# Hybrid layer: index-selected attention, mLSTM branch, and convolutional gated feed-forward

A Trainium2 kernel in Tile, and a series of changes to it. Each change is traced through the code, then its result is given.

The kernel normalizes 512 tokens in four blocks of 128 and projects them through `w_in`. It combines an attention branch over selected keys with an mLSTM branch through `w_out`, then runs a gated feed-forward. For the projections, each fp32 operand is split into a high and a low F32R part, and TensorE accumulates three products per term in PSUM banks of the tags "mm", "lg", "tp" and "av". `merge` interleaves a main list of matmul steps with lists of side steps, while `take`, `split_to` and `load_to` stream and split weights ahead of use. The down projection is computed as seven block products into four bank pairs, which `add` and, for the last sums, `final` fold into `x`; `final` and `store` then apply the last normalization and write the output. Tracked accesses and tile slots order the engines.

## The inputs

The reference program's inputs, by name, type and shape:

~~~text
x: float32 [1, 512, 1024]
norm_mix: float32 [1, 1024]
w_in: float32 [1, 1024, 3664]
mlstm_conv_w: float32 [1, 4, 512]
mlstm_conv_b: float32 [1, 512]
i_bias: float32 [1, 4]
f_bias: float32 [1, 4]
mlstm_norm: float32 [1, 512]
idx_k_norm: float32 [1, 64]
rel_bias: float32 [32, 8]
w_out: float32 [1, 1024, 1024]
norm_ffn: float32 [1, 1024]
w_up: float32 [1, 1024, 5632]
ffn_conv_w: float32 [1, 3, 5632]
ffn_conv_b: float32 [1, 5632]
w_down: float32 [1, 2816, 1024]
norm_final: float32 [1024]
~~~

## The kernel

This version passes the check below. Parts that the changes do not touch are left out, as marked.

~~~python
from collections import deque
from contextlib import ExitStack
import numpy as np
import concourse.bass as bass
import concourse.tile as tile
from concourse import mybir
from concourse._compat import with_exitstack
F32 = mybir.dt.float32
F32R = mybir.dt.float32r
BF = mybir.dt.bfloat16
AF = mybir.ActivationFunctionType
OP = mybir.AluOpType
S, D, DFF, NB = 512, 1024, 2816, 4
EPS = 1e-6
BIG = 1.0e30
MASKED = -2.0e38
TAKEN = -3.0e38
def bcast_rows(ap, n, p=128, off=0):
    return bass.AP(tensor=ap.tensor, offset=ap.offset + off, ap=[[0, p], [1, n]])
def merge(main, *sides, later=None):
    order = [((i + 0.5) / len(main), 0, i, f) for i, f in enumerate(main)]
    for n, (a, b, steps) in enumerate(sides):
        cost = [getattr(f, "cost", 1.0) for f in steps]
        at = np.cumsum(cost) - 0.5 * np.array(cost)
        order += [(a + (b - a) * at[i] / sum(cost), n + 1, i, f) for i, f in enumerate(steps)]
    for _, _, _, f in sorted(order, key=lambda z: z[:3]):
        g = later.popleft() if later else None
        f()
        if g:
            g()
@with_exitstack
def hybrid_layer(ctx: ExitStack, tc: tile.TileContext, a, out):
    nc = tc.nc
    ctx.enter_context(tc.manual_schedule())
    consts = ctx.enter_context(tc.tile_pool(name="consts", bufs=1))
    wp = ctx.enter_context(tc.tile_pool(name="weights", bufs=2))
    big = ctx.enter_context(tc.tile_pool(name="big", bufs=1))
    small = ctx.enter_context(tc.tile_pool(name="small", bufs=2))
    ps = ctx.enter_context(tc.tile_pool(name="ps", bufs=2, space=bass.MemoryType.PSUM))
    dram = ctx.enter_context(tc.tile_pool(name="dram", bufs=1, space=bass.MemoryType.DRAM))
    small.tile([128, 40], F32, name="pad", bufs=1)
    att = ExitStack()
    ap = att.enter_context(tc.tile_pool(name="att", bufs=1))
    def bank(tag):
        return ps.tile([128, 512], F32, name="bank_" + tag, tag=tag, bufs={"mm": 2, "lg": 3, "tp": 2, "av": 1}[tag])
    mm_tags = ["mm"]
    def mm_bank():
        mm_tags.append(mm_tags.pop(0))
        return bank(mm_tags[-1])
    raws, subs, nload, nsplit, first_down = [], [], [0], [0], []
    def add_raw(pieces, cuts, place=None):
        raws.append([pieces, place])
        for view, shape in cuts:
            subs.append([len(raws) - 1, view, shape, None])
    def load_to(n):
        while nload[0] < min(n, len(raws)):
            i = nload[0]
            raw = raws[i][1]
            if callable(raw):
                raws[i][1] = raw = raw()
            elif raw is None:
                raws[i][1] = raw = wp.tile([128, 2048], F32, name="raw", tag="raw", bufs=2)
            for dst, src in raws[i][0](raw):
                nc.sync.dma_start(dst, src)
            nload[0] += 1
    later = deque()
    def merged(main, *sides):
        merge(main, *sides, later=later)
        while later:
            later.popleft()()
    def split_to(n):
        while nsplit[0] < min(n, len(subs)):
            split_next()
    def split_soon(n):
        for i in range(nsplit[0], min(n, len(subs))):
            later.append(lambda i=i: split_to(i + 1))
    def split_next():
        i = nsplit[0]
# ... lines 79 to 82 left out
        hi = wp.tile([128, 1024], F32R, name="whi", tag="whi", bufs=4)
        lo = wp.tile([128, 1024], F32R, name="wlo", tag="wlo", bufs=4)
        hv = hi[:, :cnt].rearrange("p (a b) -> p a b", a=shape[0])
        lv = lo[:, :cnt].rearrange("p (a b) -> p a b", a=shape[0])
        split(hv, lv, src, nc.gpsimd if i in on_pool else None)
        subs[i][3] = (hv, lv)
        nsplit[0] += 1
        if i + 1 < len(subs) and subs[i + 1][0] != r:
            load_to(r + (5 if i + 1 >= first_down[0] else 3))
    def split(hv, lv, src, eng=None):
        nc.scalar.activation(hv, src, AF.Copy)
        (eng or nc.vector).tensor_tensor(lv, src, hv.bitcast(F32), OP.subtract)
    def cols(w, ncol, c0, width=256):
        def pieces(raw):
            dst = raw[:, :8 * width].rearrange("p (k c) -> p k c", k=8)
            src = bass.AP(tensor=w.tensor, offset=w.offset + c0, ap=[[ncol, 128], [128 * ncol, 8], [1, width]])
            return [(dst, src)]
        return pieces
    def fm_cut(j, width=256):
        return (lambda raw: raw[:, :8 * width].rearrange("p (k c) -> p k c", k=8)[:, :, j * 128:(j + 1) * 128], (8, 128))
    def tm_cut(j):
        return (lambda raw: raw.rearrange("p (k c) -> p k c", k=8)[:, 4 * j:4 * j + 4, :], (4, 256))
    def row_cut(j):
        return (lambda raw: raw[:, j * 1024:(j + 1) * 1024].rearrange("p (a b) -> p a b", a=2), (2, 512))
    def rows(w, k0):
        v = w.rearrange("o (k p) c -> (o k) p c", p=128)
        return lambda raw: [(raw.rearrange("p (k c) -> p k c", k=2), v[k0:k0 + 2].rearrange("k p c -> p k c"))]
    w_in, DIN, NF = a["w_in"], 3664, DFF // 128
    def first_pieces(raw):
        own = ((0, 2568, 256), (256, 3592, 72), (328, 1536, 8))
        def piece(c, c0, n, k0, k1):
            return raw[:, k0:k1, c:c + n], bass.AP(tensor=w_in.tensor, offset=w_in.offset + c0 + k0 * 128 * DIN,
                                                   ap=[[DIN, 128], [128 * DIN, k1 - k0], [1, n]])
        return [piece(c, c0, n, 0, 3) for c, c0, n in own] + [(x[1], x_in[1])] + [piece(0, 2568, 256, 3, 6)] + [
            piece(c, c0, n, 3, 8) for c, c0, n in own[1:]] + [piece(0, 2568, 256, 6, 8)]
    first_raw = ap.tile([128, 8, 336], F32, name="first_raw", tag="T", bufs=1)
    add_raw(first_pieces, [(lambda raw, k=k, n=n: raw[:, k:k + n, :], (n, 336)) for k, n in ((0, 3), (3, 3), (6, 2))],
            first_raw)
    for c0 in (3080, 3336):
        add_raw(cols(w_in, DIN, c0), [fm_cut(0), fm_cut(1)])
    for c0 in (1544, 1800, 2056, 2312):
        add_raw(cols(w_in, DIN, c0), [fm_cut(0), fm_cut(1)])
    add_raw(cols(w_in, DIN, 2824), [tm_cut(0), tm_cut(1)])
    for c0 in (0, 256):
        add_raw(cols(w_in, DIN, c0), [fm_cut(0), fm_cut(1)])
    for c0 in (512, 768, 1024, 1280):
        add_raw(cols(w_in, DIN, c0), [tm_cut(0), tm_cut(1)])
    for k0 in (4, 6, 0, 2):
        add_raw(rows(a["w_out"], k0), [row_cut(0), row_cut(1)])
    for c2 in range(NF // 2):
        raws.append([cols(a["w_up"], 2 * DFF, c2 * 256), None])
        raws.append([cols(a["w_up"], 2 * DFF, DFF + c2 * 256), None])
        for j in range(2):
            for r in (len(raws) - 2, len(raws) - 1):
                subs.append([r, *fm_cut(j), None])
    HF = NF // 2
    cut2 = [(k, min(2, HF - k)) for k in range(0, HF, 2)]
    tq = [dram.tile([128, 4, n, 512], F32, name=f"tq{j}") for j, (k, n) in enumerate(cut2)]
    wd = a["w_down"].rearrange("o (k p) c -> (o k) p c", p=128)
    halfbufs = []
    def half_place(i):
        def f():
            if i % 4 in (0, 2) and i < 4:
                halfbufs.append(wp.tile([128, 2048], F32, name="raw", tag="raw", bufs=2))
            return halfbufs[i % 4 // 2][:, i % 2 * 1024:(i % 2 + 1) * 1024]
        return f
    first_down.append(len(subs))
    for i, (q, f2, d2) in enumerate(((None, 0, 0), (None, 1, 0), (3, 0, 0), (0, 0, 0), (1, 0, 0), (None, 1, 1), (2, 0, 0))):
        for j, (k, n) in enumerate(cut2):
            src = (tq[j][:, q] if q is not None else
                   wd[f2 * HF + k:f2 * HF + k + n, :, d2 * 512:(d2 + 1) * 512].rearrange("k p c -> p k c"))
            view = lambda raw, n=n: raw[:, :n * 512].rearrange("p (k c) -> p k c", k=n)
            add_raw(lambda raw, view=view, src=src: [(view(raw), src)], [(view, (n, 512))], half_place(6 * i + j))
    sub_i, look = [0], [2]
    on_pool = set(range(6, 25)) | {35,37,39}
    def take(n=1):
        i = sub_i[0]
        sub_i[0] += n
        split_to(i + n)
        split_soon(i + n + min(look[0], 4 - n))
        return [subs[j][3] for j in range(i, i + n)]
    def mm3(ps_, lh, ll, rh, rl, first, last):
        nc.tensor.matmul(ps_, lh, rh, start=first, stop=False)
        nc.tensor.matmul(ps_, lh, rl, start=False, stop=False)
        nc.tensor.matmul(ps_, ll, rh, start=False, stop=last)
    def fm_steps(act, evac, cols_=128, tok=((0, 512),)):
        st = {}
        def open_():
            (st["w"],) = take()
            st["ps"] = mm_bank()[:cols_, :]
        def part(t0, t1, k0, k1):
            wh, wl = st["w"]
            for k in range(k0, k1):
                mm3(st["ps"][:, t0:t1], wh[:, k, :], wl[:, k, :], act[0][:, k, t0:t1], act[1][:, k, t0:t1],
                    k == 0, k == 7)
# ... lines 178 to 186 left out
        return steps
    def tm_steps(act, evac):
        st = {}
        steps = []
        def part(t, j):
            if t == 0 and j == 0:
                st["w"] = take(2)
            if j == 0:
                st["ps"] = mm_bank()[:, :256]
            sl = slice(t * 128, (t + 1) * 128)
            wh, wl = st["w"][j]
            for i in range(4):
                k = 4 * j + i
                ah, al = act[0][:, k, sl], act[1][:, k, sl]
                nc.tensor.matmul(st["ps"], ah, wh[:, i, :], start=(k == 0), stop=False)
                nc.tensor.matmul(st["ps"], al, wh[:, i, :], start=False, stop=False)
                nc.tensor.matmul(st["ps"], ah, wl[:, i, :], start=False, stop=(k == 7))
            if j == 1:
                evac(t, st["ps"])
        for t in range(NB):
            for j in range(2):
                steps.append(lambda t=t, j=j: part(t, j))
        return steps
    x_in = a["x"].rearrange("b (t p) d -> (b t) p d", p=128)
    x = [big.tile([128, D], F32, name=f"x{t}") for t in range(NB)]
    early = big.tile([128, 8 * S], F32, name="early", tag="B0")
    qv = big.tile([128, 8, S], F32, name="qv", tag="B1")
# ... lines 214 to 221 left out
    cw = consts.tile([128, 5, 4], F32)
    fw = consts.tile([128, 4, 44], F32)
    gate_b = consts.tile([128, 2, 4], F32)
    gidx = consts.tile([128, 64], F32)
    gml = big.tile([128, 512], F32, name="gml", tag="gain0")
    cds = big.tile([64, 512], F32R, name="cds", tag="gain1")
# ... lines 228 to 237 left out
    ones = consts.tile([128, 128], F32)
    nc.vector.memset(ones, 1.0)
    ident = consts.tile([128, 128], F32)
# ... lines 241 to 243 left out
    mhalf = consts.tile([128, 8], F32)
# ... lines 245 to 248 left out
    def gains(row):
        g = [big.tile([128, 512], F32, name="gain", tag=f"gain{i}") for i in range(2)]
        for i in range(2):
            nc.gpsimd.dma_start(g[i], bcast_rows(row, 512, off=i * 512))
        return g
    def rsqrt_mean(dst, ss, n):
        w = ss.shape[-1]
        nc.gpsimd.tensor_scalar(dst, ss, 1.0 / n, EPS, op0=OP.mult, op1=OP.add)
        nc.gpsimd.tensor_tensor(dst, dst, mhalf[:, :w], OP.pow)
    def to_features(src, hv, lv, t):
        for half in range(2):
            pt = bank("tp")
            for j in range(4):
                c = half * 4 + j
                nc.tensor.transpose(pt[:, j * 128:(j + 1) * 128], src[:, c * 128:(c + 1) * 128], ident)
            sl = slice(t * 128, (t + 1) * 128)
            split(hv[:, half * 4:half * 4 + 4, sl], lv[:, half * 4:half * 4 + 4, sl],
                  pt.rearrange("p (j c) -> p j c", j=4))
    hh = ap.tile([128, 8, S], F32R, name="hh", tag="A", bufs=2)
    hl = ap.tile([128, 8, S], F32R, name="hl", tag="A", bufs=2)
# ... lines 269 to 272 left out
    mq = ap.tile([128, 2, S], F32, name="mq")
    mk = ap.tile([128, 2, S], F32, name="mk")
    def norm_sq(t):
        ss = small.tile([128, 1], F32, name="ss", bufs=4)
        rs_in[t] = r = small.tile([128, 1], F32, name="r", bufs=4)
# ... lines 278 to 282 left out
        s2 = small.tile([128, 1], F32, name="ss", bufs=4)
# ... lines 284 to 288 left out
    def norm_stt(t):
        xn = xns[t] = ap.tile([128, D], F32, name="xn", tag="w5k", bufs=2)
        for hf in range(2):
            cs = slice(hf * 512, (hf + 1) * 512)
            nc.vector.scalar_tensor_tensor(xn[:, cs], x[t][:, cs], rs_in[t], pgm[hf], op0=OP.mult, op1=OP.mult)
    H = (hh, hl)
    iqS = ap.tile([128, 8, 384], F32R, name="iqS", tag="T", bufs=1)
    def to_iq(c):
        def evac(pz):
            for h, a_, b_ in ((2 * c, slice(0, 64), slice(64, 128)), (2 * c + 1, slice(64, 128), slice(0, 64))):
                nc.scalar.activation(iqS[a_, h, :], pz[a_, 128:], AF.Copy)
                nc.vector.tensor_tensor(iqS[b_, h, :], pz[a_, 128:], iqS[a_, h, :].bitcast(F32), OP.subtract)
        return evac
    misc = ap.tile([128, NB, 80], F32, name="misc")
# ... lines 303 to 338 left out
    tri_u = consts.tile([128, 128], F32)
    tri_l = consts.tile([128, 128], F32)
    identb = consts.tile([128, 128], BF)
    causal = consts.tile([128, 128], BF)
    skew = dram.tile([8, 640], F32, name="skew")
# ... lines 344 to 354 left out
    def params_bias():
        rrow = early[64:72, 0:640]
        for c0, c1 in ((0, 512), (512, 640)):
            pr = bank("tp")
            nc.tensor.matmul(pr[:8, :c1 - c0], rbs, oh[:, c0:c1], start=True, stop=True)
            nc.vector.tensor_copy(rrow[:, c0:c1], pr[:8, :c1 - c0])
        nc.gpsimd.dma_start(skew, rrow)
    bias = {}
    def params_bias2():
        bias["T"] = T = ap.tile([128, 8, 512], F32, name="T", tag="T", bufs=1)
        nc.gpsimd.dma_start(T, bass.AP(tensor=skew.tensor, offset=skew.offset, ap=[[1, 128], [640, 8], [1, 512]]))
    def backwards(v):
        (p, _), (step, n) = v.ap
        return bass.AP(tensor=v.tensor, offset=v.offset + (n - 1) * step, ap=[[p, 128], [-step, n]])
    def params_conv():
        pc = bank("tp")
        nc.tensor.transpose(pc[:, :20], crow, ident[:20, :20])
        nc.vector.tensor_copy(cw.rearrange("p a b -> p (a b)"), pc[:, :20])
        pf = bank("tp")
        for j in range(4):
            nc.tensor.transpose(pf[:, j * 44:(j + 1) * 44], frow[:, j, :], ident[:44, :44])
        nc.vector.tensor_copy(fw.rearrange("p a b -> p (a b)"), pf[:, :176])
    ikn = ap.tile([128, NB, 128], F32, name="ikn", tag="wB", bufs=3)
    ikh = ap.tile([128, S], F32R, name="ikh", tag="Q", bufs=2)
    ikl = ap.tile([128, S], F32R, name="ikl", tag="Q", bufs=2)
    iw = ap.tile([128, NB, 8], F32, name="iw")
    def misc_a():
        ssk = small.tile([128, NB], F32, name="ssk")
        for t in range(NB):
            nc.scalar.activation(ikn[:, t, :64], misc[:, t, :64], AF.Square, accum_out=ssk[:, t:t + 1])
        rk = small.tile([128, NB], F32, name="rk")
        rsqrt_mean(rk, ssk, 64)
        nc.vector.tensor_scalar(iw, misc[:, :, 64:72], float(np.float32(8 ** -0.5)), None, op0=OP.mult)
        for t in range(NB):
            for d in range(2):
                nc.vector.scalar_tensor_tensor(ikn[:, t, d * 64:(d + 1) * 64], misc[:, t, :64], rk[:, t:t + 1], gidx,
                                               op0=OP.mult, op1=OP.mult)
    def misc_b():
        pk = bank("tp")
        for t in range(NB):
            nc.tensor.transpose(pk[:, t * 128:(t + 1) * 128], ikn[:, t, :], ident)
        split(ikh, ikl, pk)
    score = {t: ap.tile([128, (t + 1) * 128], F32, name=f"score{t}") for t in range(1, NB)}
    def idx_steps():
        items = [(t, h) for h in range(8) for t in range(1, NB)]
        st = {}
        def step(i):
# ... lines 402 to 408 left out
            if 0 <= i - 1 < len(items):
                t, h = items[i - 1]
                w = (t + 1) * 128
                rl = ap.tile([128, 512], F32, name="rl", tag="wA", bufs=3)
# ... lines 413 to 426 left out
    keep = {t: ap.tile([128, (t + 1) * 128], BF, name=f"keep{t}") for t in range(1, NB)}
    def top_steps(t):
# ... lines 429 to 431 left out
        def largest():
            m8[0] = small.tile([128, 8], F32, name="m8")
            nc.vector.max(m8[0], acc)
        def strike():
            nc.vector.match_replace(acc, m8[0], acc, TAKEN)
        def fin():
            nc.vector.tensor_scalar(keep[t][:, :w], acc, TAKEN, -BIG, op0=OP.not_equal, op1=OP.mult)
        return [largest, strike] * 16 + [fin]
    ig = ap.tile([128, NB, 4], F32, name="ig")
    lf = ap.tile([128, NB, 4], F32, name="lf")
    gs = ap.tile([128, NB, 4], F32, name="gs")
    rc = ap.tile([128, 4, NB, 4], F32, name="rc")
    pick = ap.tile([64, 4], F32R, name="pick")
    em = ap.tile([128, NB, 4], F32, name="em")
    G = {}
    rowsp = []
    def flat(v):
        return v.rearrange("p t h -> p (t h)")
    def gate_1():
# ... lines 451 to 453 left out
        G["fp"], G["ey"], G["u1"], G["lu"], G["ru"] = (small.tile([128, NB, 4], F32, name=n)
# ... lines 455 to 460 left out
    def gate_2():
        u1, ey, lu, ru = G["u1"], G["ey"], G["lu"], G["ru"]
        nc.vector.tensor_scalar(u1, ey, 1.0, None, op0=OP.add)
        nc.scalar.activation(lu, u1, AF.Ln)
        nc.vector.reciprocal(ru, u1)
        nc.vector.tensor_scalar(u1, u1, -1.0, None, op0=OP.add)
        nc.vector.tensor_tensor(ey, ey, u1, OP.subtract)
        nc.vector.tensor_tensor(ey, ey, ru, OP.mult)
    def gate_3():
        lu = G["lu"]
        nc.vector.tensor_tensor(lu, lu, G["ey"], OP.add)
        nc.vector.scalar_tensor_tensor(lf, G["fp"], 0.0, lu, op0=OP.min, op1=OP.subtract)
# ... lines 473 to 482 left out
    def gate_5():
        two = ap.tile([4, 2, NB, 128], F32, name="rows2", tag="w5k", bufs=2)
        rowsp.extend([two[:, 0], two[:, 1]])
        pl = bank("tp")
        for t in range(NB):
            nc.tensor.transpose(pl[:4, t * 128:(t + 1) * 128], lf[:, t, :], ident)
        nc.scalar.activation(flat(rowsp[0]), pl[:4, :], AF.Copy)
# ... lines 490 to 500 left out
    def gate_7():
        pm2 = bank("tp")
        for t in range(NB):
            nc.tensor.matmul(pm2[:, t * 4:(t + 1) * 4], G["m"][:, t, :], ident[:4, :4], start=True, stop=True)
        nc.scalar.activation(flat(em), pm2[:, :16], AF.Exp, scale=-1.0)
# ... lines 506 to 513 left out
    kS = big.tile([128, 8, S], F32R, name="kS", tag="B0")
    def to_aq(c):
        return lambda pz: nc.scalar.activation(aqT[:, c, :], pz, AF.Copy, scale=0.125)
    def to_ak(c):
        def evac(pz):
            k_ = ap.tile([128, S], F32, name="k_", tag="wB", bufs=3)
            nc.scalar.activation(k_, pz, AF.Copy)
            for h, a_, b_ in ((2 * c, slice(0, 64), slice(64, 128)), (2 * c + 1, slice(64, 128), slice(0, 64))):
                nc.scalar.activation(kS[a_, h, :], k_[a_, :], AF.Copy)
                (nc.gpsimd if h < 5 else nc.vector).tensor_tensor(kS[b_, h, :], k_[a_, :], kS[a_, h, :].bitcast(F32),
                                                                    OP.subtract)
        return evac
    def to_av(c2):
        return lambda t, pz: nc.scalar.activation(av[:, t, c2 * 256:(c2 + 1) * 256], pz, AF.Copy)
    ha, rsum, pout = {}, {}, {}
    qlz = ap.tile([128, 2, 2, 128], F32R, name="ql")
    def zeros():
        nc.gpsimd.tensor_scalar(qlz.rearrange("p a b c -> p (a b) c"), ident[:, None, :].to_broadcast([128, 4, 128]), 0.0,
                                None, op0=OP.mult)
    def att_steps(ts):
# ... lines 534 to 536 left out
        def queries(j):
            t, g = divmod(j, 2)
            qd = ap.tile([128, 2, 2, 128], F32R, name="qd", tag="Q", bufs=2)
            src = aqT[:, 2 * g:2 * g + 2, t * 128:(t + 1) * 128]
            for i, a_, b_ in ((0, slice(0, 64), slice(64, 128)), (1, slice(64, 128), slice(0, 64))):
                nc.scalar.activation(qd[a_, :, i, :], src[a_], AF.Copy)
                nc.gpsimd.tensor_copy(qd[b_, :, i, :], src[a_])
            qp[j] = qd
        def second(p):
            t, c = divmod(p, 4)
            src = aqT[:, c, t * 128:(t + 1) * 128]
            for i, a_ in ((0, slice(0, 64)), (1, slice(64, 128))):
                nc.vector.tensor_tensor(qlz[a_, p % 2, i, :], src[a_], qp[p // 2][a_, c % 2, i, :].bitcast(F32), OP.subtract)
        def step(i):
# ... lines 551 to 563 left out
            if 0 <= i - 3 < n:
# ... lines 565 to 570 left out
                pT = ap.tile([128, 512], F32, name="pT", tag="wA", bufs=3)
# ... lines 572 to 576 left out
            if 0 <= i - 1 < n:
                t, h = items[i - 1]
                w = (t + 1) * 128
                if h == 0:
                    rsum[t] = small.tile([128, 8], F32, name="rs")
                l = ap.tile([128, 512], F32, name="l", tag="wB", bufs=3)
                nm = small.tile([128, 1], F32, name="nm", bufs=4)
# ... lines 584 to 594 left out
            if 0 <= i - 5 < n:
# ... lines 596 to 602 left out
                if h == 7:
                    rr = small.tile([128, 8], F32, name="rr")
                    nc.vector.reciprocal(rr, rsum[t])
                    ha[t] = aqT[:, :, t * 128:(t + 1) * 128]
                    nc.vector.tensor_tensor(ha[t].rearrange("p c (h d) -> p c h d", h=2),
                                            po.rearrange("p (c h d) -> p c h d", c=4, h=2),
                                            rr.rearrange("p (c h) -> p c h", c=4)[:, :, :, None].to_broadcast([128, 4, 2, 64]),
                                            OP.mult)
        def costed(i):
            def f():
                step(i)
            f.cost = items[min(i, n - 1)][0] + 2.947
            return f
        def ready():
            zeros()
            queries(0)
            second(0)
            second(1)
        return [ready] + [costed(i) for i in range(n + 5)]
    main = []
    for c in range(4):
        main += fm_steps(H, to_aq(c))
    for c in range(4):
        main += fm_steps(H, to_ak(c))
    main += tm_steps(H, to_av(1))
    att_ = att_steps(range(NB))
    top3 = top_steps(3)
    mm_tags[:] = ["mm", "mm", "av"][:3]
    merged(main, (0.0, 0.1, idx[16:]), (0.3, 0.5, gates_a), (0.1, 0.34, top_steps(1)), (0.34, 0.7, top_steps(2)),
           (0.7, 0.97, top3[:6]), (0.3, 0.32, [params_bias2]), (0.75, 0.76, [att_[0]]))
    mv = ap.tile([128, NB, 4, 130], F32, name="mv")
    def to_conv(c):
        def evac(pz):
            y = (mq if c < 2 else mk)[:, c % 2, :]
            nc.scalar.activation(y, pz, AF.Identity, bias=cw[:, 4, c:c + 1], scale=cw[:, 3, c:c + 1])
            def tap(d):
                nc.vector.scalar_tensor_tensor(y[:, d:], pz[:, :S - d], cw[:, 3 - d, c:c + 1], y[:, d:],
                                               op0=OP.mult, op1=OP.add)
            later.extend(lambda d=d: tap(d) for d in (3, 2, 1))
        return evac
    def to_mv(c2):
        return lambda t, pz: nc.scalar.activation(mv[:, t, 2 * c2:2 * c2 + 2, :128],
                                                  pz.rearrange("p (h d) -> p h d", h=2), AF.Copy)
    past = []
    def to_mo(c2):
        return lambda t, pz: nc.vector.tensor_copy(past[0][:, t, c2 * 256:(c2 + 1) * 256], pz)
    def silus():
        nc.gpsimd.memset(mv[:, :, :, 128:130], 1.0)
        nc.scalar.activation(mq, mq, AF.Silu)
        nc.scalar.activation(mk, mk, AF.Silu)
    place = {(sb, t): (sb if t == sb else 4 + [0, 3, 5, 6][sb] + t - sb - 1) * 128
             for sb in range(NB) for t in range(sb, NB)}
    scs = {}
    den = ap.tile([128, NB, 4], F32, name="den")
    ssh = ap.tile([128, NB, 4], F32, name="ssh")
    def weight_steps():
        def decay(h):
            pcb = bank("lg")
            nc.tensor.matmul(pcb, pick[:, h:h + 1].to_broadcast([64, 128]), cds, start=True, stop=True)
            sc = (ap.tile([128, 1280], F32, name="sc", tag="w5k", bufs=2) if h < 2 else
                  past[0].rearrange("p a b -> p (a b)")[:, 2048:3328] if h == 2 else
                  qv.rearrange("p a b -> p (a b)")[:, 2048:3328])
            scs[h] = sc
# ... lines 666 to 676 left out
        kh, qh, ql = {}, {}, {}
        own = [(slice(0, 64), slice(64, 128)), (slice(64, 128), slice(0, 64))]
        def part(i):
            return ap.tile([128, S], F32R, name="part", **(dict(tag="wA", bufs=3) if i < 3 else dict(tag="wB", bufs=3) if i < 6
                                                           else dict(tag="Q", bufs=2)))
        def zeros(h):
            b_ = own[h % 2][1]
            if h == 2:
                ql["two"] = ap.tile([128, 2, S], F32R, name="mql", tag="mk")
            ql[h] = ql["two"][:, h - 2, :] if h >= 2 else ap.tile([128, S], F32R, name="mql", tag=("ql", "score3")[h])
            nc.gpsimd.tensor_scalar(ql[h][b_].rearrange("p (t c) -> p t c", t=NB),
                                    ident[b_, None, :].to_broadcast([64, NB, 128]), 0.0, None, op0=OP.mult)
        def keys(h):
            if h == 0:
# ... lines 691 to 699 left out
        def queries(h):
            a_, b_ = own[h % 2]
            qh[h], src = part(4 + h), mq[a_, h // 2, :]
            nc.scalar.activation(qh[h][a_], src, AF.Copy)
            if h < 2:
                nc.scalar.activation(qh[h][b_], src, AF.Copy)
            else:
                nc.gpsimd.tensor_copy(qh[h][b_], src)
            nc.vector.tensor_tensor(ql[h][a_], src, qh[h][a_].bitcast(F32), OP.subtract)
# ... lines 709 to 730 left out
    def head_steps(pair):
# ... lines 732 to 734 left out
        def step(j):
            if j < NB:
                t = j
                pn = bank("lg")[:, :260].rearrange("p (h d) -> p h d", h=2)
                st[t] = pn
                for i, h in enumerate(hs):
# ... lines 741 to 744 left out
                d_ = den[:, t, cs]
                nc.vector.tensor_scalar(d_, pn[:, :, 128], -1.0, None, op0=OP.mult)
                nc.vector.tensor_tensor(d_, pn[:, :, 128], d_, OP.max)
                nc.vector.tensor_tensor(d_, d_, em[:, t, cs], OP.max)
                nc.vector.reciprocal(d_, d_)
                for i, h in enumerate(hs):
                    junk = ap.tile([128, 128], BF, name="junk", bufs=2)
                    nc.scalar.activation(junk, pn[:, i, :128], AF.Square, scale=den[:, t, h:h + 1],
                                         accum_out=ssh[:, t, h:h + 1])
                s2 = small.tile([128, 2], F32, name="s2", bufs=4)
# ... lines 755 to 764 left out
    past.append(big.tile([128, 8, S], F32, name="past", tag="B0"))
    so = past[0][:, 0:4, :]
    mixa = ap.tile([128, 2, 4, S], F32R, name="mixa", tag="T", bufs=1)
    def to_mix(src, mix, t):
        pt = bank("tp")
        for j in range(4):
            nc.tensor.transpose(pt[:, j * 128:(j + 1) * 128], src[:, j, :], ident)
        sl = slice(t * 128, (t + 1) * 128)
        split(mix[:, 0, :, sl], mix[:, 1, :, sl], pt.rearrange("p (j c) -> p j c", j=4))
    mm_tags[:] = ["mm", "mm", "av"]
    main = tm_steps(H, to_mv(1))
    for c2 in range(2):
        main += tm_steps(H, to_mo(c2))
    merged(main, (0.0, 0.05, decays[2:]), (0.05, 0.45, parts), (0.48, 1.0, qks),
           (0.16, 0.6, [lambda t=t: to_mix(ha[t], mixa, t) for t in range(NB)]))
    def gate_out(t):
        nc.scalar.activation(so[:, t, :], so[:, t, :], AF.Sigmoid)
        nc.gpsimd.tensor_tensor(so[:, t, :], so[:, t, :], gml, OP.mult)
    mixm = ap.tile([128, 2, 4, S], F32R, name="mixm", tag="A", bufs=2)
    def out_steps(mix, done, first, last, ahead=4):
        st = {}
        order = [(t, hf, j) for t in range(NB) for hf in range(2) for j in range(4)]
        if first:
            order[:8] = [(0, hf, j) for j in range(4) for hf in range(2)]
        if last:
            order[24:] = [(NB - 1, hf, j) for j in range(4) for hf in range(2)]
        def part(t, hf, j):
            if t == 0 and hf == 0 and j == 0:
                st["w"] = take(4)
            if j == 0:
                st[hf] = mm_bank()
            sl = slice(t * 128, (t + 1) * 128)
            wh, wl = st["w"][j]
            nc.tensor.matmul(st[hf], mix[:, 0, j, sl], wh[:, hf, :], start=(j == 0), stop=False)
            nc.tensor.matmul(st[hf], mix[:, 1, j, sl], wh[:, hf, :], start=False, stop=False)
            nc.tensor.matmul(st[hf], mix[:, 0, j, sl], wl[:, hf, :], start=False, stop=(j == 3))
            if t == NB - 1 and hf == 1 and j < ahead:
                split_to(nsplit[0] + 1)
            if j == 3:
                xs = x[t][:, hf * 512:(hf + 1) * 512]
                nc.vector.tensor_tensor(xs, st[hf], xs, OP.add)
                done(t, hf)
        return [lambda z=z: part(*z) for z in order]
    head0, head1 = head_steps(0), head_steps(1)
    main = out_steps(mixa, lambda t, hf: None, True, True)
    hm_steps = [lambda t=t: to_mix(so[:, t, :].rearrange("p (c d) -> p c d", c=4), mixm, t) for t in range(NB)]
    merged(main, (0.0, 0.355, [lambda: gate_out(0), head0[0], lambda: gate_out(1), head0[1], lambda: gate_out(2), head0[2],
                            lambda: gate_out(3), head0[3], head0[4]]),
          (0.355, 1.0, [head1[0], head1[1], head1[2], hm_steps[0], head1[3], hm_steps[1], head1[4], hm_steps[2],
                      hm_steps[3]]))
    gffn = gains(a["norm_ffn"])
    fh = big.tile([128, 8, S], F32R, name="fh", tag="B0")
    fl = big.tile([128, 8, S], F32R, name="fl", tag="B1")
    ss2 = small.tile([128, NB, 2], F32, name="ss2", bufs=1)
    def normed(t, hf):
        if hf == 0:
            xns[t] = ap.tile([128, D], F32, name="xn", tag="w5k", bufs=2)
# ... lines 822 to 826 left out
        ss = small.tile([128, 1], F32, name="ss", bufs=4)
        nc.vector.tensor_tensor(ss, ss2[:, t, 0:1], ss2[:, t, 1:2], OP.add)
        r = small.tile([128, 1], F32, name="r", bufs=4)
# ... lines 830 to 833 left out
    def feats(t):
        to_features(xns[t], fh, fl, t)
# ... lines 836 to 840 left out
    ffn = {}
    def conv3(y, pz, c):
        nc.scalar.activation(y, pz, AF.Identity, bias=fw[:, 3, c:c + 1], scale=fw[:, 2, c:c + 1])
        nc.vector.scalar_tensor_tensor(y[:, 2:], pz[:, :S - 2], fw[:, 0, c:c + 1], y[:, 2:], op0=OP.mult, op1=OP.add)
        nc.vector.scalar_tensor_tensor(y[:, 1:], pz[:, :S - 1], fw[:, 1, c:c + 1], y[:, 1:], op0=OP.mult, op1=OP.add)
    F = (fh, fl)
    ys = {}
    def to_gate(c):
        def evac(pz):
            ys[c] = ffn["p"].tile([128, 2, S], F32, name="yc", tag="yc", bufs=3)
            conv3(ys[c][:, 0, :], pz, c)
            nc.scalar.activation(ys[c][:, 0, :], ys[c][:, 0, :], AF.Silu)
        return evac
    def to_val(c):
        def evac(pz):
            y, g = ys.pop(c), ffn["y"]
            conv3(y[:, 1, :], pz, NF + c)
            nc.gpsimd.tensor_tensor(g[:, c, :], y[:, 0, :], y[:, 1, :], OP.mult)
            def parts():
                if c < HF:
                    split(ffn["a"][0][:, c, :], ffn["a"][1][:, c, :], g[:, c, :256])
                else:
                    nc.vector.tensor_tensor(ffn["s1"][:, c - HF, :], g[:, c - HF, 256:], g[:, c, 256:], OP.add)
            later.append(parts)
            def third():
                d = c - HF
                nc.vector.tensor_tensor(g[:, d, 256:], g[:, d, :256], g[:, d, 256:], OP.subtract)
# ... lines 868 to 880 left out
    ffn["p"] = ctx.enter_context(tc.tile_pool(name="ffn", bufs=2))
    ffn["y"] = ffn["p"].tile([128, NF, S], F32, name="y", bufs=1)
    ffn["a"] = [ffn["p"].tile([128, HF, 256], F32R, name=n, bufs=1) for n in ("gh", "gl")]
    ffn["s1"] = ffn["p"].tile([128, HF, 256], F32, name="s1", bufs=1)
    prep = ffn["p"].tile([128, 4, 512], F32, name="prep", tag="s2", bufs=1)
    def prep_steps(k):
        def load():
            nc.gpsimd.dma_start(prep.rearrange("p (f d) c -> p f (d c)", f=2),
                                bass.AP(tensor=wd.tensor, offset=wd.offset + k * 128 * D,
                                        ap=[[D, 128], [HF * 128 * D, 2], [1, D]]))
        def comb(o, x_, y_):
            nc.vector.tensor_tensor(prep[:, o, :], prep[:, x_, :], prep[:, y_, :], OP.subtract)
        def store():
            nc.gpsimd.dma_start(tq[k // 2][:, :, k % 2, :], prep)
        def rest():
            pass
        return [load, rest, rest, rest, lambda: comb(0, 1, 0), lambda: comb(1, 3, 1), lambda: comb(3, 3, 0),
                lambda: comb(2, 2, 3), rest, store, rest, rest]
    main = g1[:2] + g0[2:] + v0[2:] + g1[2:] + fm_steps(F, to_val(1))
    for c in range(2, NF):
        main += fm_steps(F, to_gate(c)) + fm_steps(F, to_val(c))
    merged(main, (0.0, 0.99, [f for k in range(HF) for f in prep_steps(k)]))
    gfin = gains(a["norm_final"])
    pair = [[bank(tag) for tag in tags] for tags in (("lg", "lg"), ("lg", "tp"), ("tp", "av"), ("mm", "mm"))]
    y, s1 = ffn["y"], ffn["s1"]
    s2 = ffn["p"].tile([128, HF, 256], F32, name="s2", tag="s2", bufs=1)
    ops = [ffn["a"], [big.tile([128, HF, 256], F32R, name=n, tag=t) for n, t in (("bh", "B0"), ("bl", "B1"))]]
    thirds = [slice(0, 4), slice(4, 8), slice(8, HF)]
    def operand(i, src):
        return [lambda z=z: split(ops[i % 2][0][:, z, :], ops[i % 2][1][:, z, :], src[:, z, :]) for z in thirds]
    def add(b, t2, d2):
        def f(t):
            xs = x[2 * t2 + t][:, d2 * 512:(d2 + 1) * 512]
            nc.vector.tensor_tensor(xs, pair[b][t], xs, OP.add)
        return [lambda t=t: f(t) for t in range(2)]
    def second(z):
        nc.vector.tensor_tensor(s2[:, z, :], s1[:, z, :], y[:, z, :256], OP.subtract)
    def fourth(z):
        nc.vector.tensor_tensor(s2[:, z, :], y[:, HF + z.start:HF + z.stop, :256], s2[:, z, :], OP.subtract)
    def mm_down(i, c, t, w, b_, c0=0, c1=512, first=False, last=False):
        (gh, gl), (wh, wl) = ops[i % 2], w
        sl, cs = slice(t * 128, (t + 1) * 128), slice(c0, c1)
        nc.tensor.matmul(b_[:, cs], gh[:, c, sl], wh[:, cs], start=first, stop=False, skip_group_check=True)
        nc.tensor.matmul(b_[:, cs], gl[:, c, sl], wh[:, cs], start=False, stop=False, skip_group_check=True)
        nc.tensor.matmul(b_[:, cs], gh[:, c, sl], wl[:, cs], start=False, stop=last, skip_group_check=True)
    def product(i, b, fresh, chunks):
        st = {}
        def part(k, n, j, t):
            if j == 0 and t == 0:
                (st["w"],) = take()
            mm_down(i, k + j, t, [w_[:, j, :] for w_ in st["w"]], pair[b][t], first=fresh and k + j == 0, last=k + j == HF - 1)
        return [lambda k=k, n=n, j=j, t=t: part(k, n, j, t) for k, n in chunks for j in range(n) for t in range(2)]
    o_v = out.rearrange("b (t p) d -> (b t) p d", p=128)
    fin = {}
    def final(t, c0, c1, sums=None):
        if sums:
            b_, e0, e1 = sums
            nc.vector.tensor_tensor(x[t][:, e0:e1], b_, x[t][:, e0:e1], OP.add)
        if t not in fin:
            fin[t] = [ffn["p"].tile([128, D], F32, name="xn", tag="yc", bufs=3), small.tile([128, 3], F32, name="ssf", bufs=4), 0, None]
        xn, ssf, i, sofar = fin[t]
        if sums and t == NB - 1:
            nc.vector.tensor_tensor_reduce(xn[:, c0:c1], x[t][:, c0:c1], x[t][:, c0:c1], 1.0, 0.0, OP.mult, OP.add,
                                           ssf[:, i:i + 1])
        else:
            nc.scalar.activation(xn[:, c0:c1], x[t][:, c0:c1], AF.Square, accum_out=ssf[:, i:i + 1])
        ms = small.tile([128, 1], F32, name="ms", bufs=8)
        if i == 0:
            nc.vector.tensor_scalar(ms, ssf[:, 0:1], 1.0 / D, EPS, op0=OP.mult, op1=OP.add)
        else:
            nc.vector.scalar_tensor_tensor(ms, ssf[:, i:i + 1], 1.0 / D, sofar, op0=OP.mult, op1=OP.add)
        fin[t][2:] = [i + 1, ms]
        if c1 - c0 == 512:
            nc.vector.tensor_tensor(x[t][:, c0:c1], x[t][:, c0:c1], gfin[c0 // 512], OP.mult)
        elif c1 == 512:
            nc.vector.tensor_tensor(x[t][:, :512], x[t][:, :512], gfin[0], OP.mult)
    def store(t):
        xn, _, _, ms = fin[t]
        r = small.tile([128, 1], F32, name="r", bufs=4)
        nc.gpsimd.tensor_tensor(r, ms, mhalf[:, :1], OP.pow)
        nc.vector.tensor_scalar(xn[:, :512], x[t][:, :512], r, None, op0=OP.mult)
        nc.sync.dma_start(o_v[t][:, :512], xn[:, :512])
        nc.scalar.activation(xn[:, 512:], x[t][:, 512:], AF.Copy, scale=r)
        nc.scalar.dma_start(o_v[t][:, 512:], xn[:, 512:])
    a12, a22, s3 = y[:, HF:, :256], y[:, HF:, 256:], y[:, :HF, 256:]
    run = ((0, 0, True, operand(1, a12) + [lambda z=z: second(z) for z in thirds]),
           (1, 1, True, operand(2, s2) + add(0, 0, 0)),
           (2, 2, True, operand(3, s1) + add(1, 0, 0) + [lambda z=z: fourth(z) for z in thirds]),
           (3, 3, True, operand(4, s3) + add(2, 0, 1) + add(0, 0, 1)),
           (4, 2, False, operand(5, s2) + add(3, 1, 1) + add(0, 1, 1)),
           (5, 3, False, operand(6, a22) + add(2, 1, 1) + add(0, 1, 0) +
            [lambda: final(0, 0, 512), lambda: final(1, 0, 512), lambda: final(2, 512, 1024)]))
    for i, b, fresh, sides in run:
        merge(product(i, b, fresh, cut2), (0.0 if i else 0.2, 0.95 if i else 1.0, sides), later=later)
    rest = [lambda: None]
    ends = add(3, 0, 1) + [lambda: final(0, 512, 1024)] + rest + [lambda: final(1, 512, 1024), lambda: store(0)] + rest + [
        lambda: store(1), lambda: final(3, 512, 1024)]
    merge(product(6, 2, False, cut2[:4]), (0.0, 1.0, ends), later=later)
    while later:
        later.popleft()()
    ws = [(k + j, [w_[:, j, :] for w_ in w]) for (k, n), w in zip(cut2[4:], take(2)) for j in range(n)]
    own = bank("lg")
    for c, w in ws:
        mm_down(6, c, 0, w, pair[2][0], last=c == HF - 1)
    final(2, 0, 512, (pair[2][0], 0, 512))
    store(2)
    for c, w in ws:
        mm_down(6, c, 1, w, pair[2][1], 0, 256, last=c == HF - 1)
    final(3, 0, 256, (pair[2][1], 0, 512))
    for c, w in ws:
        mm_down(6, c, 1, w, own, 256, 512, first=c == ws[0][0], last=c == HF - 1)
    final(3, 256, 512, (own[:, 256:], 256, 512))
    store(3)
def bucket_onehot():
    d = np.maximum(np.arange(640) - 127, 0)
    f = np.log(np.maximum(d, 1).astype(np.float32) / np.float32(16)) / np.float32(np.log(8.0)) * np.float32(16)
    large = np.minimum(16 + f.astype(np.int32), 31)
    b = np.where(d < 16, d, large)
    return (b[None, :] == np.arange(32)[:, None]).astype(np.float32)
_INS = ['x', 'norm_mix', 'w_in', 'mlstm_conv_w', 'mlstm_conv_b', 'i_bias', 'f_bias', 'mlstm_norm', 'idx_k_norm',
        'rel_bias', 'w_out', 'norm_ffn', 'w_up', 'ffn_conv_w', 'ffn_conv_b', 'w_down', 'norm_final']
def kernel(**inputs):
    import concourse.bacc as _bacc
    from concourse.bass_utils import run_bass_kernel_spmd as _run
    nc = _bacc.Bacc("TRN2", target_bir_lowering=False, num_devices=1)
    given = {n: inputs[n] for n in _INS}
    given["onehot"] = bucket_onehot()
    arrays, args = {}, {}
    for name, v in given.items():
        v = np.ascontiguousarray(v)
        arrays[f"in_{name}_dram"] = v
        args[name] = nc.dram_tensor(f"in_{name}_dram", v.shape, mybir.dt.from_np(v.dtype), kind="ExternalInput").ap()
    out = nc.dram_tensor("out_0_dram", (1, S, D), F32, kind="ExternalOutput").ap()
# ... lines 1014 to 1018 left out
~~~

## The check

Each version is built for the chip and then run in the instruction-level simulator with its race detector on. The run must end, and the outputs must be finite and agree with the reference within bounds. A version can fail by a data race (a PSUM bank conflict among them), a semaphore race, a deadlock, NaN or inf, wrong values, a read of memory that it has not written, or a refusal by the build. The simulator fills memory that was never written with NaN and refuses most reads of bytes that still belong to an earlier tile. Tile gives a tile its slot at its first write; tiles of one tag take their slots in the order in which the code first writes them, while other ready work may be reordered; a deadlock over slots is found when the kernel is built.

## Change 1, to the kernel above

~~~diff
--- before.py
+++ after.py
@@ -38,7 +38,7 @@
     small = ctx.enter_context(tc.tile_pool(name="small", bufs=2))
     ps = ctx.enter_context(tc.tile_pool(name="ps", bufs=2, space=bass.MemoryType.PSUM))
     dram = ctx.enter_context(tc.tile_pool(name="dram", bufs=1, space=bass.MemoryType.DRAM))
-    small.tile([128, 40], F32, name="pad", bufs=1)
+    small.tile([128, 88], F32, name="pad", bufs=1)
     att = ExitStack()
     ap = att.enter_context(tc.tile_pool(name="att", bufs=1))
     def bank(tag):
@@ -937,21 +937,21 @@
             b_, e0, e1 = sums
             nc.vector.tensor_tensor(x[t][:, e0:e1], b_, x[t][:, e0:e1], OP.add)
         if t not in fin:
-            fin[t] = [ffn["p"].tile([128, D], F32, name="xn", tag="yc", bufs=3), small.tile([128, 3], F32, name="ssf", bufs=4), 0, None]
+            fin[t] = [ffn["p"].tile([128, D], F32, name="xn", tag="yc", bufs=3), small.tile([128, 3], F32, name="ssf"), 0, None]
         xn, ssf, i, sofar = fin[t]
         if sums and t == NB - 1:
             nc.vector.tensor_tensor_reduce(xn[:, c0:c1], x[t][:, c0:c1], x[t][:, c0:c1], 1.0, 0.0, OP.mult, OP.add,
                                            ssf[:, i:i + 1])
         else:
             nc.scalar.activation(xn[:, c0:c1], x[t][:, c0:c1], AF.Square, accum_out=ssf[:, i:i + 1])
-        ms = small.tile([128, 1], F32, name="ms", bufs=8)
+        ms = small.tile([128, 1], F32, name="ms", bufs=4)
         if i == 0:
             nc.vector.tensor_scalar(ms, ssf[:, 0:1], 1.0 / D, EPS, op0=OP.mult, op1=OP.add)
         else:
             nc.vector.scalar_tensor_tensor(ms, ssf[:, i:i + 1], 1.0 / D, sofar, op0=OP.mult, op1=OP.add)
         fin[t][2:] = [i + 1, ms]
         if c1 - c0 == 512:
-            nc.vector.tensor_tensor(x[t][:, c0:c1], x[t][:, c0:c1], gfin[c0 // 512], OP.mult)
+            (nc.vector if sums else nc.gpsimd).tensor_tensor(x[t][:, c0:c1], x[t][:, c0:c1], gfin[c0 // 512], OP.mult)
         elif c1 == 512:
             nc.vector.tensor_tensor(x[t][:, :512], x[t][:, :512], gfin[0], OP.mult)
     def store(t):
@@ -968,13 +968,12 @@
            (2, 2, True, operand(3, s1) + add(1, 0, 0) + [lambda z=z: fourth(z) for z in thirds]),
            (3, 3, True, operand(4, s3) + add(2, 0, 1) + add(0, 0, 1)),
            (4, 2, False, operand(5, s2) + add(3, 1, 1) + add(0, 1, 1)),
-           (5, 3, False, operand(6, a22) + add(2, 1, 1) + add(0, 1, 0) +
-            [lambda: final(0, 0, 512), lambda: final(1, 0, 512), lambda: final(2, 512, 1024)]))
+           (5, 3, False, operand(6, a22) + add(2, 1, 1) + add(0, 1, 0)))
     for i, b, fresh, sides in run:
-        merge(product(i, b, fresh, cut2), (0.0 if i else 0.2, 0.95 if i else 1.0, sides), later=later)
-    rest = [lambda: None]
-    ends = add(3, 0, 1) + [lambda: final(0, 512, 1024)] + rest + [lambda: final(1, 512, 1024), lambda: store(0)] + rest + [
-        lambda: store(1), lambda: final(3, 512, 1024)]
+        merge(product(i, b, fresh, cut2), (0.0, 0.95, sides), later=later)
+    ends = add(3, 0, 1) + [lambda: final(0, 0, 512), lambda: final(0, 512, 1024), lambda: store(0),
+                           lambda: final(1, 0, 512), lambda: final(1, 512, 1024), lambda: store(1),
+                           lambda: final(2, 512, 1024), lambda: final(3, 512, 1024)]
     merge(product(6, 2, False, cut2[:4]), (0.0, 1.0, ends), later=later)
     while later:
         later.popleft()()
~~~

The change gives `ssf` two slots and `ms` four, enlarges `pad`, moves the full-half `gfin` multiplications without `sums` to `nc.gpsimd`, and regroups the `final` and `store` calls by token block in `ends`. Two things are to be checked: whether every `ssf` and `ms` tile finds a free slot at its first write, and whether each `nc.gpsimd` multiplication of `x[t]` falls between the square and `store`.

`ends` runs both `final` calls of block 0, `store(0)`, both of block 1, `store(1)`, then `final(2, 512, 1024)` and `final(3, 512, 1024)`. Block 0's `ssf` is last read in `final(0, 512, 1024)`, block 1's in `final(1, 512, 1024)`; blocks 2 and 3 then take those two slots. The `final` calls write nine `ms` tiles. The fifth to ninth reuse the slots of the first to fifth, whose last readers are the second `ms`, `store(0)`, the fourth `ms`, `store(1)` and the seventh `ms`. Each reader is issued before the write that needs its slot, so no wait closes a circle. At 32 bytes per slot, 64 + 128 bytes go and `pad` adds 48 × 4 = 192.

`add(3, 0, 1)`, the last sum into blocks 0 and 1, opens `ends`; the upper halves of blocks 2 and 3 were complete after `add(2, 1, 1)`. Inside `final`, the `AF.Square` reads the half before the `nc.gpsimd` multiplication overwrites it, and `store` reads it afterwards. These overlapping accesses are tracked, so semaphores order the engines. `x` and `gfin` lie in SBUF, which GpSimd reaches, and calls with `sums` stay on `nc.vector`. The sides of product 0 now start at 0.0 instead of 0.2; they write `ops[1]` and `s2`, while the matmuls of product 0 read `ops[0]`, and their inputs `y` and `s1` were written before `run`.

Verdict: it passes the check.

Result: the version passed the check.

## Change 2, to the kernel above

This one passes the check and is taken as given; a later change starts from it.

~~~diff
--- before.py
+++ after.py
@@ -125,8 +125,12 @@
     add_raw(cols(w_in, DIN, 2824), [tm_cut(0), tm_cut(1)])
     for c0 in (0, 256):
         add_raw(cols(w_in, DIN, c0), [fm_cut(0), fm_cut(1)])
-    for c0 in (512, 768, 1024, 1280):
+    for c0 in (512, 768):
         add_raw(cols(w_in, DIN, c0), [tm_cut(0), tm_cut(1)])
+    for k0 in (0, 4):
+        add_raw(lambda raw, k0=k0: [(raw.rearrange("p (k c) -> p k c", k=4),
+                                     bass.AP(tensor=w_in.tensor, offset=w_in.offset + k0 * 128 * DIN + 1024,
+                                             ap=[[DIN, 128], [128 * DIN, 4], [1, 512]]))], [row_cut(0), row_cut(1)])
     for k0 in (4, 6, 0, 2):
         add_raw(rows(a["w_out"], k0), [row_cut(0), row_cut(1)])
     for c2 in range(NF // 2):
@@ -644,8 +648,23 @@
         return lambda t, pz: nc.scalar.activation(mv[:, t, 2 * c2:2 * c2 + 2, :128],
                                                   pz.rearrange("p (h d) -> p h d", h=2), AF.Copy)
     past = []
-    def to_mo(c2):
-        return lambda t, pz: nc.vector.tensor_copy(past[0][:, t, c2 * 256:(c2 + 1) * 256], pz)
+    def mo_steps():
+        st = {}
+        def part(j, t):
+            if j == 0:
+                st[t] = bank(("mm", "mm", "av", "lg")[t])
+            if t == 0:
+                (st["w"],) = take()
+            sl = slice(t * 128, (t + 1) * 128)
+            wh, wl = st["w"]
+            for i in range(2):
+                k = 2 * j + i
+                nc.tensor.matmul(st[t], hh[:, k, sl], wh[:, i, :], start=(k == 0), stop=False)
+                nc.tensor.matmul(st[t], hl[:, k, sl], wh[:, i, :], start=False, stop=False)
+                nc.tensor.matmul(st[t], hh[:, k, sl], wl[:, i, :], start=False, stop=(k == 7))
+            if j == 3:
+                nc.vector.tensor_copy(past[0][:, t, :], st[t])
+        return [lambda j=j, t=t: part(j, t) for j in range(4) for t in range(NB)]
     def silus():
         nc.gpsimd.memset(mv[:, :, :, 128:130], 1.0)
         nc.scalar.activation(mq, mq, AF.Silu)
@@ -772,9 +791,7 @@
         sl = slice(t * 128, (t + 1) * 128)
         split(mix[:, 0, :, sl], mix[:, 1, :, sl], pt.rearrange("p (j c) -> p j c", j=4))
     mm_tags[:] = ["mm", "mm", "av"]
-    main = tm_steps(H, to_mv(1))
-    for c2 in range(2):
-        main += tm_steps(H, to_mo(c2))
+    main = tm_steps(H, to_mv(1)) + mo_steps()
     merged(main, (0.0, 0.05, decays[2:]), (0.05, 0.45, parts), (0.48, 1.0, qks),
            (0.16, 0.6, [lambda t=t: to_mix(ha[t], mixa, t) for t in range(NB)]))
     def gate_out(t):
~~~

## Change 3, on top of change 2

~~~diff
--- before.py
+++ after.py
@@ -954,7 +954,7 @@
             b_, e0, e1 = sums
             nc.vector.tensor_tensor(x[t][:, e0:e1], b_, x[t][:, e0:e1], OP.add)
         if t not in fin:
-            fin[t] = [ffn["p"].tile([128, D], F32, name="xn", tag="yc", bufs=3), small.tile([128, 3], F32, name="ssf", bufs=4), 0, None]
+            fin[t] = [ffn["p"].tile([128, D], F32, name="xn", tag="yc", bufs=3), small.tile([128, 3], F32, name="ssf"), 0, None]
         xn, ssf, i, sofar = fin[t]
         if sums and t == NB - 1:
             nc.vector.tensor_tensor_reduce(xn[:, c0:c1], x[t][:, c0:c1], x[t][:, c0:c1], 1.0, 0.0, OP.mult, OP.add,
~~~

The change drops `bufs=4` from the `ssf` tile in `final`, so its tag takes the default of two slots from the `small` pool. Two things are to be checked: whether each of the four `ssf` tiles can get a slot at its first write in the order of the `final` calls, and whether every `ssf` column is read into `ms` before its slot passes on.

The last entry of `run` ends its sides with `final(0, 0, 512)`, `final(1, 0, 512)` and `final(2, 512, 1024)`. Each is the first call for its block, finds `t not in fin`, and first writes a new `ssf` through `accum_out=ssf[:, i:i + 1]`. Column 1 of blocks 0 and 1 is used only by `final(0, 512, 1024)` and `final(1, 512, 1024)`, which stand later, in `ends`. At block 2's first write both slots are therefore held and none is free.

Reordering cannot open the circle. Block 0's tile is released only after `final(0, 512, 1024)` reads column 1 into the fourth `ms`. Tiles of tag "ms" are first written in code order, so that waits for the third `ms`, which `final(2, 512, 1024)` computes from the `ssf` that has no slot. Block 1's release needs the fifth `ms`, further behind.

Column 0 of blocks 0 and 1 is read at once by `nc.vector.tensor_scalar(ms, ssf[:, 0:1], 1.0 / D, EPS, op0=OP.mult, op1=OP.add)`. Column 1 still has a write and a read to come, so no column is lost: neither slot ever passes on, and the build deadlocks.

Verdict: it deadlocks.

Result: the version deadlocked.

~~~text
DeadlockException: Deadlock detected!
Tile ssf_5518 (needed by I-5519, InstActivation from kernel.py::963) is waiting for a slot of tag 'ssf' (without tag= or offset=, a tile's tag is its name) of pool 'small' (bufs=2); all of that tag's slots are held by ssf_5489, ssf_5506.
If the tiles on a line above must be live at the same time, raise bufs= for their tag or give some of them another tag.
  line 1031, in kernel: with tile.TileContext(nc) as tc:
~~~

## Change 4, to the kernel above

~~~diff
--- before.py
+++ after.py
@@ -38,7 +38,7 @@
     small = ctx.enter_context(tc.tile_pool(name="small", bufs=2))
     ps = ctx.enter_context(tc.tile_pool(name="ps", bufs=2, space=bass.MemoryType.PSUM))
     dram = ctx.enter_context(tc.tile_pool(name="dram", bufs=1, space=bass.MemoryType.DRAM))
-    small.tile([128, 40], F32, name="pad", bufs=1)
+    small.tile([128, 88], F32, name="pad", bufs=1)
     att = ExitStack()
     ap = att.enter_context(tc.tile_pool(name="att", bufs=1))
     def bank(tag):
@@ -937,7 +937,7 @@
             b_, e0, e1 = sums
             nc.vector.tensor_tensor(x[t][:, e0:e1], b_, x[t][:, e0:e1], OP.add)
         if t not in fin:
-            fin[t] = [ffn["p"].tile([128, D], F32, name="xn", tag="yc", bufs=3), small.tile([128, 3], F32, name="ssf", bufs=4), 0, None]
+            fin[t] = [ffn["p"].tile([128, D], F32, name="xn", tag="yc", bufs=3), small.tile([128, 3], F32, name="ssf"), 0, None]
         xn, ssf, i, sofar = fin[t]
         if sums and t == NB - 1:
             nc.vector.tensor_tensor_reduce(xn[:, c0:c1], x[t][:, c0:c1], x[t][:, c0:c1], 1.0, 0.0, OP.mult, OP.add,
~~~

The change widens `pad` from 40 to 88 columns and lets `ssf` in `final` take the two default slots of `small` in place of four. Two things are to be checked: whether SBUF holds all pools with `small` at its new size, and whether each `ssf` tile can get a slot at its first write in the order of the `final` calls in `run` and `ends`.

Slots are padded to 32 bytes per partition. `pad` grows from 160 to 352 bytes and `ssf` shrinks from four slots to two, 128 bytes to 64, so `small` gains 128 bytes per partition. No name is bound to `pad`, so no instruction accesses it and it orders nothing. Whatever the room, the slot order at the second place must hold too, and it decides.

Two calls in the last entry of `run`, `final(0, 0, 512)` and `final(1, 0, 512)`, fill the two `ssf` slots. Both tiles stay live, because their second columns belong to `final(0, 512, 1024)` and `final(1, 512, 1024)` in `ends`. Between these pairs stands `final(2, 512, 1024)`, whose `AF.Square` activation is the first write of a third `ssf`: three tiles, two slots.

That activation waits for block 0 or block 1. Block 0's last reader writes the fourth `ms`, and tag order holds it behind the third, which needs the third `ssf`. Block 1's last reader writes the fifth `ms`, behind the fourth. The eight `ms` slots do not help, since their order blocks. Each side waits for the other, and the build finds a deadlock.

Verdict: it deadlocks.

Result: the version deadlocked.

~~~text
DeadlockException: Deadlock detected!
Tile ssf_5622 (needed by I-5623, InstActivation from kernel.py::946) is waiting for a slot of tag 'ssf' (without tag= or offset=, a tile's tag is its name) of pool 'small' (bufs=2); all of that tag's slots are held by ssf_5593, ssf_5610.
If the tiles on a line above must be live at the same time, raise bufs= for their tag or give some of them another tag.
  line 1014, in kernel: with tile.TileContext(nc) as tc:
~~~
